# A change to a kernel

A Trainium2 kernel in raw Bass. Each change is traced through the code before it is run; then its result is given, and at the end why.

## The inputs

From the reference program:

~~~python
D_MODEL = 1024
BATCH = 1
SEQ = 512
DEPTH = 2
CTX_LEN = 256
GRID_W = 64
N_EVEN = (DEPTH + 1) // 2
N_ODD = DEPTH // 2
N_ADA = 9
D_FF = 2816
HY_WIDTH = 512
RG_WIDTH = 512
EV_IN = 3 * HY_WIDTH + 2 * RG_WIDTH
EV_MIX = HY_WIDTH + RG_WIDTH
HY_SHORT = 3
HY_EMB = 33
HY_BANDS = (HY_EMB - 1) // 2
HY_FILT_HIDDEN = 64
HY_TARGET = 1e-2
HY_DECAY_PCT_SHORT = 0.3
HY_DECAY_PCT_LONG = 1.5
HY_MAX_DECAY = math.log(HY_TARGET) / HY_DECAY_PCT_SHORT
HY_MIN_DECAY = math.log(HY_TARGET) / HY_DECAY_PCT_LONG
HY_SHIFT = 0.05
RG_CONV = 4
RG_PAD_L = 2
RG_PAD_R = 1
RG_BLOCKS = 8
RG_BLOCK_DIM = RG_WIDTH // RG_BLOCKS
RG_C = 8.0
MLA_HEADS = 16
MLA_Q_LORA = 768
MLA_KV_LORA = 256
MLA_NOPE = 64
MLA_ROPE = 32
MLA_V = 64
MLA_IN = MLA_Q_LORA + MLA_KV_LORA + MLA_ROPE
MLA_SCALE = (MLA_NOPE + MLA_ROPE) ** -0.5
ROPE_AXIS_PAIRS = MLA_ROPE // 4
ROPE_BASE = 10000.0
Q_BLOCK = 128
ALPHA = (2.0 * DEPTH) ** 0.25
BETA = (8.0 * DEPTH) ** -0.25
LN_EPS = 1e-6
RMS_EPS = 1e-6
~~~

The reference program's inputs, by name, type and shape:

~~~text
x: float32 [1, 512, 1024]
c: float32 [1, 1024]
ctx: float32 [1, 256, 1024]
c_ctx: float32 [1024]
ada_w: float32 [2, 1024, 9216]
ada_b: float32 [2, 9216]
ln_g: float32 [2, 3, 1024]
ln_b: float32 [2, 3, 1024]
ffn_w_in: float32 [2, 2, 1024, 5632]
ffn_w_out: float32 [2, 2, 2816, 1024]
ev_w_in: float32 [1, 1024, 2560]
ev_w_out: float32 [1, 1024, 1024]
hy_conv_w: float32 [1, 3, 1536]
hy_conv_b: float32 [1, 1536]
hy_filt_w1: float32 [1, 33, 64]
hy_filt_b1: float32 [1, 64]
hy_filt_w2: float32 [1, 64, 64]
hy_filt_b2: float32 [1, 64]
hy_filt_w3: float32 [1, 64, 1024]
hy_sin_freq: float32 [1, 2, 64]
hy_bias: float32 [1, 512]
rg_conv_w: float32 [1, 4, 512]
rg_conv_b: float32 [1, 512]
rg_a_w: float32 [1, 2, 8, 64, 64]
rg_a_b: float32 [1, 2, 512]
rg_x_w: float32 [1, 2, 8, 64, 64]
rg_x_b: float32 [1, 2, 512]
rg_lambda: float32 [1, 2, 512]
mla_w_in: float32 [1, 1024, 1056]
mla_q_norm: float32 [1, 768]
mla_kv_norm: float32 [1, 256]
mla_w_q_up: float32 [1, 768, 1536]
mla_w_kv_up: float32 [1, 256, 2048]
mla_w_out: float32 [1, 1024, 1024]
~~~

## The kernel

This version passes the check below. Parts that the changes do not touch are left out, as marked.

~~~python
import math
from contextlib import ExitStack
import numpy as np
import concourse.bass as bass
from concourse import mybir
P = 128
D = 1024
KC = D // P
LAT, CTX = 512, 256
TOK = LAT + CTX
SEGS = ((0, LAT), (LAT, CTX))
HALF = TOK // 2
# ... lines 13 to 16 left out
FI = FC // 2
# ... lines 18 to 33 left out
TB = TOK // P
# ... lines 35 to 48 left out
ADA_RING = 4
# ... lines 50 to 61 left out
def constants():
# ... lines 63 to 77 left out
    win = np.concatenate(win).reshape(TB, P, HY)
# ... lines 79 to 101 left out
def build(nc, A, out):
# ... lines 103 to 119 left out
    RAW = [sb(f"RAW{s}", [P, 1024]) for s in range(2)]
# ... lines 121 to 177 left out
    XIN = place("XIN", [P, TB, D])
# ... lines 179 to 185 left out
    FILT = place("FILT", [P, TB, 2, HY])
# ... lines 187 to 189 left out
    WINT = place("WINT", [P, TB, 2, HY])
# ... lines 191 to 215 left out
    SLAB, KFS, TMP = [], [], []
    for n in range(2):
        place = region(h_at + 24576 * n, h_at + 24576 * n + 12288)
        SLAB.append(place(f"SLAB{n}", [P, 1024]))
# ... lines 220 to 239 left out
    VALL = sb("VALL", [P, PAIRS, 2, TB, 2, VD], F32R, at=h_at)
# ... lines 241 to 255 left out
    PTH = [place(f"PTH{z}", [P, TB, 2 * P], F32R) for z in range(2)]
    PTL = [place(f"PTL{z}", [P, TB, 2 * P], F32R) for z in range(2)]
# ... lines 258 to 275 left out
    hi_done, lo_done = sem("hi_done"), sem("lo_done")
# ... lines 277 to 281 left out
    evac = sem("evac")
    ln_add, ln_sum, ln_var, ln_mu, ln_cen, ln_sq, ln_std, ln_rstd, ln_n, ln_h32, ln_x = (
        sem(f"ln_{n}") for n in ("add", "sum", "var", "mu", "cen", "sq", "std", "rstd", "n", "h32", "x"))
    flt_in, tab_in, kf_out = sem("flt_in"), sem("tab_in"), [sem(f"kf_out{n}") for n in range(2)]
    f_pe, f_sin, f_dve, f_win, f_filt, f_spec = (sem(f"f_{n}") for n in ("pe", "sin", "dve", "win", "filt", "spec"))
    spl = sem("spl")
    pad_zero, conv, mx_taken = sem("pad_zero"), sem("conv"), sem("mx_taken")
    ut_pe, ut_ok = sem("ut_pe"), sem("ut_ok")
    bd_zero, bd_in = sem("bd_zero"), [sem(f"bd_in{n}") for n in range(2)]
    gate_pe = sem("gate_pe")
    r_sig, r_exp, r_tanh, r_sqrt = (sem(f"r_{n}") for n in ("sig", "exp", "tanh", "sqrt"))
    r_in, r_sq, r_m, r_b, r_scan, r_y, y_rg = (sem(f"r_{n}") for n in ("in", "sq", "m", "b", "scan", "y", "y_rg"))
    slab_in, kfs_in = [sem(f"slab_in{n}") for n in range(2)], [sem(f"kfs_in{n}") for n in range(2)]
    inv_in = [sem(f"inv_in{n}") for n in range(1 + LB)]
    df_pe, df_y, inv_pe, y_hy, hy_t = (sem(n) for n in ("df_pe", "df_y", "inv_pe", "y_hy", "hy_t"))
    m_taken, mr_sq, mr_pe, mr_std, mr_rs, mr_n, mr_hi, mr_lo = (
        sem(f"m_{n}") for n in ("taken", "rms_sq", "rms_pe", "rms_std", "rms_rs", "rms_n", "rms_hi", "rms_lo"))
    rot_in, v_in, v_hi, v_lo, v_pe, v_th, v_tl, kr, krp = (
        sem(n) for n in ("rot_in", "v_in", "v_hi", "v_lo", "v_pe", "v_th", "v_tl", "kr", "krp"))
    wr_in, wk_in = [sem(f"wr_in{z}") for z in range(2)], sem("wk_in")
    wq_main, wq_swap, wq_ok, wk_hi, wk_ok = (sem(n) for n in ("wq_main", "wq_swap", "wq_ok", "wk_hi", "wk_ok"))
    q_pe, k_pe, q_rot, q_hi, q_lo, k_ev, k_hi, k_lo = (
        sem(n) for n in ("q_pe", "k_pe", "q_rot", "q_hi", "q_lo", "k_ev", "k_hi", "k_lo"))
    s_pe, s_max, s_nb, s_exp, s_inv, s_norm, t_pe, pt_hi, pt_lo, av_pe, o_tmp, o_add = (
        sem(n) for n in ("s_pe", "s_max", "s_nb", "s_exp", "s_inv", "s_norm", "t_pe", "pt_hi", "pt_lo", "av_pe", "o_tmp", "o_add"))
    g_hi, g_lo, g_mix, g_pe, g_p1, g_add = (sem(f"seven_{n}") for n in ("hi", "lo", "mix", "pe", "p1", "add"))
    t_mix, t_hi, t_lo = (sem(f"t_{n}") for n in ("mix", "hi", "lo"))
    och_hi, och_lo = sem("och_hi"), sem("och_lo")
    fin_x, fin_tr, fin_cp = sem("fin_x"), sem("fin_tr"), sem("fin_cp")
    h_hi, h_lo = sem("h_hi"), sem("h_lo")
    out_in = sem("out_in")
    count = dict(q=0, A=0, B=0, W=0, evac=0, g=0, gB=0, gs=0, ln=0, h=0, tr=0, ada=0, taken=0)
    class Counts:
        def __init__(self, q, A, B, W, evac, g, gB, gs, ln, h, tr, ada, taken):
            self.q, self.A, self.B, self.W, self.evac, self.g = q, A, B, W, evac, g
            self.gB, self.gs, self.ln, self.h, self.tr, self.ada, self.taken = gB, gs, ln, h, tr, ada, taken
    plan = {}
    def stage(name, **steps):
        plan[name] = Counts(**count)
        for k, v in steps.items():
            count[k] += v
    def ffn_plan(name, S, ada=0):
        stage(name, ada=ada, q=6 * FI, A=S * FI, B=S * FI, W=KC * S * FI, evac=KC * S * FI, g=FI, gB=FI - 1 + S, gs=S * FI)
    def ln_plan(name, S):
        stage(name, ln=S, h=KC * S)
    stage("vec", tr=VT)
    stage("x", tr=2 * KC)
    stage("ada_first", ada=ADA_FIRST)
    stage("h0", h=KC * 2)
    ffn_plan("ffn0", 2, ada=N_ADA - ADA_FIRST)
    ln_plan("ln0", 2)
    stage("ev_in", q=20, A=15, B=15, taken=40)
    stage("ev_out", q=8, A=6, B=3, W=3, evac=16)
    ln_plan("ln1", 2)
    ffn_plan("ffn1", 2, ada=N_ADA)
    ln_plan("ln2", 2)
    ffn_plan("ffn2", 2)
    ln_plan("ln3", 2)
    stage("mla_in", q=9, A=3 + 2 + 2, B=2 + 2)
    stage("mla_out", q=8, A=4, B=4, evac=8)
    ln_plan("ln4", 1)
    ffn_plan("ffn3", 1)
    stage("final", ln=1)
    def raw_slot(q):
        return q % 2
    def raw_value(q, i=0, halves=6):
        return 16 * (q // 2 + 1) + i * 8 * halves
    def ffn_halves(last):
        units = [("B", 0), ("A", 1), ("W", 0)]
        if last:
            units = [u for u in units if u != ("A", 1)]
        return [(s, d, h, 2 + 2 * n + h) for n, (s, d) in enumerate(units) for h in range(2)]
    EV_CHUNKS = [c for n in range(4) for c in (12 + n, 16 + n)] + [c for n in range(4) for c in (4 + n, 8 + n)] + [0, 1, 2, 3]
    MLA_COLS = [QL, QL + P, QL + KVL] + [P * n for n in range(QC_)]
    NF = LB + CB_
    RY0 = 1 + 3 + HC
    def gate_bank(s, v):
        return PS[6 + v][:, 0:LAT] if s == 0 else PS[6][:, CTX * v:CTX * v + CTX]
    def ut_tile(t):
        return UTL[:, t, :] if t < LB else UTC[:, t - LB, :]
# ... lines 362 to 368 stand in the diff
        src = raw[:, 0:KC * ROPE].rearrange("p (k n) -> p k n", k=KC)
        dst = t[:, 0:KC * 2 * ROPE].rearrange("p (k n) -> p k n", k=KC)
        halves = lambda x: x.rearrange("p k (a f j) -> p k a f j", a=2, f=2)
        return [(src, dst[:, :, 0:ROPE])] + [(halves(src)[:, :, :, 1 - f, :], halves(dst[:, :, ROPE:2 * ROPE])[:, :, :, f, :])
                                             for f in range(2)]
    RMS = [(KV, KVC, 0, LAT, KRS, KVL), (KV, KVC, LAT, CTX, KRS, KVL), (QC, QC_, 0, LAT, QRS, QL)]
    def SC_(s):
        return PSALL[:, 2 * (s % 2):2 * (s % 2) + 2, :].rearrange("p b n -> p (b n)")[:, 0:TOK]
    TR_ = PSALL[:, 4:6, :].rearrange("p b n -> p (b n)")[:, 0:TOK].rearrange("p (t n) -> p t n", t=TB)
    MAIN = [((0, 0, QD, 0),), ((0, 0, NOPE, NOPE), (NOPE, 0, ROPE, 0))]
    SPL_N = 2 + 5 + 14 + 5
    CONVS = [("rg", n) for n in range(HC)] + [("hy", c) for n in range(HC) for c in (4 + n, 8 + n)] + [("hy", n) for n in range(HC)]
    CONV_END = []
    for n, (kind, c) in enumerate(CONVS):
        CONV_END.append((CONV_END[-1] if n else 0) + (4 if kind == "rg" else 4 if 8 <= c else 3))
    UNITS = 2 * (FI - 2) - 1
    BLOCKS = {"ffn0": 0, "ffn1": 1, "ffn2": 2}
    def wide_q(name, kind, i):
        q = plan[name].q
        if isinstance(i, int) and i == 0:
            return q + {"B": 2, "A": 4, "W0": 6}[kind]
        if isinstance(i, int) and i == FI - 1:
            return q + 6 * i + {"W1": 1, "B": 2, "W0": 4, "W1L": 5}[kind] - 6 * i
        return q + {"B": 1, "W1": 3, "A": 4, "W0": 6}[kind]
    def seven(name, slot, i):
        return UNITS * BLOCKS[name] + 2 * (i - 2) + "AB".index(slot)
    def blocks_of(part):
        H = (HHI, HLO)[part]
        T = (TH_, TL_)[part]
        return {"11": lambda k: H[:, k, 0:HALF], "21": lambda k: H[:, 4 + k, 0:HALF], "22": lambda k: H[:, 4 + k, HALF:TOK],
                "T4": lambda k: H[:, k, HALF:TOK], "T1": lambda k: T[1][k // 2][:, k % 2, :],
                "T2": lambda k: T[2][k // 2][:, k % 2, :], "T3": lambda k: T[3][k // 2][:, k % 2, :]}
    def down_groups(S):
        if S == 1:
            return [(m, 0) for m in range(KC)]
        return [(m + d, s) for m in range(0, KC, 2) for s in range(2) for d in range(2)]
    def down_bank(m, s, S):
        if S == 1:
            return PS[(6, 7, 2, 5)[m % 4]][:, :]
        return PS[6 + m % 2][:, 0:LAT] if s == 0 else PS[5][:, CTX * (m % 2):CTX * (m % 2) + CTX]
    def last_evac(name, S, a, m):
        return plan[name].evac + KC * S * (FI - 1) + KC * a + m + 1
    LAST_CTX, LAST_LAT = (0, 1, 5, 2), (6, 7, 0, 1)
    def last_bank(s, m):
        return PS[(LAST_LAT if s == 0 else LAST_CTX)[m % 4]][:, 0:SEGS[s][1]]
    LN_PARTS = {"h0": 2, "ln0": 2, "ln1": 2, "ln2": 2, "ln3": 2, "ln4": 1, "final": 1}
    def h_slot(name, a, m):
        h = plan[name].h
        if LN_PARTS[name] == 2 and a == 0:
            return H32[:, m % 4 // 2, CTX * (m % 2):CTX * (m % 2) + CTX], (h + m - 3 if m >= 4 else h)
        first = h + KC * a
        return H32[:, m % 2, :], (first + m - 1 if m >= 2 else first)
    STAT_BANKS = {"ln0": (3, 4), "ln1": (7, 6), "ln2": (3, 4), "ln3": (3, 4), "ln4": (6,), "final": (0,)}
    def adds(name, a):
        s = ORDER[LN_PARTS[name]][a]
        return X_ADDED[s] - 1, sum(X_ADDED[t] - 1 for n in LN_PARTS for b, t in enumerate(ORDER[LN_PARTS[n]])
                                   if n != "h0" and plan[n].ln + b < plan[name].ln + a)
    def stat_bank(name, s):
        return PS[STAT_BANKS[name][s]][:, 0:SEGS[s][1]]
    block = stack.enter_context(nc.Block())
    @block.sync
    def _(sp):
        rows = {}
        for name, src in (("ada_b", A["ada_b"].rearrange("l (r n) -> (l r) n", n=P)),
                          ("c", A["c"].rearrange("a (r n) -> (a r) n", n=P)),
                          ("c_ctx", A["c_ctx"].rearrange("(r n) -> r n", n=P)),
                          ("ln_g", A["ln_g"].rearrange("l j (r n) -> (l j r) n", n=P)),
                          ("ln_b", A["ln_b"].rearrange("l j (r n) -> (l j r) n", n=P)),
                          ("hy_conv_w", A["hy_conv_w"].rearrange("l j (r n) -> (l j r) n", n=P)),
                          ("hy_conv_b", A["hy_conv_b"].rearrange("l (r n) -> (l r) n", n=P)),
                          ("hy_bias", A["hy_bias"].rearrange("l (r n) -> (l r) n", n=P)),
                          ("rg_conv_w", A["rg_conv_w"].rearrange("l j (r n) -> (l j r) n", n=P)),
                          ("rg_conv_b", A["rg_conv_b"].rearrange("l (r n) -> (l r) n", n=P)),
                          ("rg_a_b", A["rg_a_b"].rearrange("l j (r n) -> (l j r) n", n=P)),
                          ("rg_x_b", A["rg_x_b"].rearrange("l j (r n) -> (l j r) n", n=P)),
                          ("rg_lambda", A["rg_lambda"].rearrange("l j (r n) -> (l j r) n", n=P)),
                          ("mla_q_norm", A["mla_q_norm"].rearrange("l (r n) -> (l r) n", n=P)),
                          ("mla_kv_norm", A["mla_kv_norm"].rearrange("l (r n) -> (l r) n", n=P))):
            rows[name] = src
        for name, first, t, r, n in vec_pieces():
            sp.dma_start(VIN[r:r + n, t, :], rows[name][first:first + n, :]).then_inc(vin_in, 16)
        for n, src in enumerate((A["hy_filt_b1"][0], A["hy_filt_b2"][0], A["hy_sin_freq"][0, 0], A["hy_sin_freq"][0, 1])):
            sp.dma_start(FVEC[:, n:n + 1], src.rearrange("(p a) -> p a", a=1)).then_inc(flt_in, 16)
        for dst, src in ((FEATS, A["feats"]), (FW1, A["hy_filt_w1"][0]), (FW2, A["hy_filt_w2"][0]), (FW3, A["hy_filt_w3"][0])):
            sp.dma_start(dst[:, :], src).then_inc(flt_in, 16)
        for t in range(LAT // P):
            sp.dma_start(XIN[:, t, :], A["x"][0, t * P:(t + 1) * P, :]).then_inc(xin_in, 16)
        for t in range(CTX // P):
            sp.dma_start(XIN[:, LAT // P + t, :], A["ctx"][0, t * P:(t + 1) * P, :]).then_inc(xin_in, 16)
        sp.dma_start(WINT[:, :, :, :], A["win"]).then_inc(tab_in, 16)
        for b in range(LB):
            sp.dma_start(FWDL[:, b, :, :, :], A["fwd_l"][b]).then_inc(tab_in, 16)
        for b in range(CB_):
            sp.dma_start(FWDC[:, b, :, :, :], A["fwd_c"][b]).then_inc(tab_in, 16)
        def ffn_load(w_in, w_out, slot, u, half, q, i=0):
            if not (isinstance(i, int) and q + 6 * i < 2):
                sp.wait_ge(lo_done, q - 1 + 6 * i)
            dst = RAW[raw_slot(q)][:, :]
            if slot == "W":
                src = w_out[bass.ds((2 * u + half) * P, P), :]
            else:
                src = w_in.rearrange("(k p) (c n) -> p k c n", p=P, n=P)[
                    :, :, bass.ds(half * FC + 2 * u + (slot == "B"), 1), :].squeeze(2)
                dst = dst.rearrange("p (k n) -> p k n", k=KC)
            sp.dma_start(dst, src).then_inc(raw_in[raw_slot(q)], 16)
        def ffn(name, w_in, w_out):
            q0 = plan[name].q
            for half in range(2):
                ffn_load(w_in, w_out, "A", 0, half, q0 + half)
            def body(i, last=False):
                for slot, d, half, j in ffn_halves(last):
                    ffn_load(w_in, w_out, slot, i + d, half, q0 + j, i)
            with sp.Fori(0, FI - 1) as i:
                body(i)
            body(FI - 1, last=True)
        def wide(name, w_in, w_out):
            def unit_load(slot, u, q, i=0):
                for half in range(2):
                    ffn_load(w_in, w_out, slot, u, half, q + half, i)
            def rows_load(half, u, q, i=0):
                sp.wait_ge(lo_done, q - 1 + 6 * i)
                sp.dma_start(RAW[raw_slot(q)][:, :].rearrange("p (c n) -> p c n", c=2),
                             w_out.rearrange("(u c p) n -> p u c n", c=2, p=P)[:, bass.ds(u, 1), :, 512 * half:512 * half + 512]
                             .squeeze(1)).then_inc(raw_in[raw_slot(q)], 16)
            unit_load("A", 0, plan[name].q)
            unit_load("B", 0, wide_q(name, "B", 0))
            unit_load("A", 1, wide_q(name, "A", 0))
            rows_load(0, 0, wide_q(name, "W0", 0))
            with sp.Fori(1, FI - 1) as i:
                unit_load("B", i, wide_q(name, "B", i), i)
                rows_load(1, i - 1, wide_q(name, "W1", i), i)
                unit_load("A", i + 1, wide_q(name, "A", i), i)
                rows_load(0, i, wide_q(name, "W0", i), i)
            last = FI - 1
            rows_load(1, last - 1, wide_q(name, "W1", last), last)
            unit_load("B", last, wide_q(name, "B", last), last)
            rows_load(0, last, wide_q(name, "W0", last), last)
            rows_load(1, last, wide_q(name, "W1L", last), last)
        wide("ffn0", A["ffn_w_in"][0, 0], A["ffn_w_out"][0, 0])
        def proj_load(w, chunk, q):
            sp.wait_ge(lo_done, q - 1)
            sp.dma_start(RAW[raw_slot(q)][:, :].rearrange("p (k n) -> p k n", k=KC),
                         w.rearrange("(k p) (c n) -> p k c n", p=P, n=P)[:, :, chunk, :])\
                .then_inc(raw_in[raw_slot(q)], 16)
        for n, c in enumerate(EV_CHUNKS):
            proj_load(A["ev_w_in"][0], c, plan["ev_in"].q + n)
        def slab_load(n):
            k, b = FREQ[n]
            src = (A["fwd_l"][b] if k == 0 else A["fwd_c"][b]).rearrange("p t s f -> p (t s f)")
            sp.dma_start(forward_slab(n)[:, 0:src.shape[1]], src).then_inc(slab_in[n % 2], 16)
        def spectra_load(n):
            sp.dma_start(KFS[n % 2][:, :, :], KF[n]).then_inc(kfs_in[n % 2], 16)
        for n in range(2):
            sp.wait_ge(kf_out[n], 16 * NF // 2)
# ... lines 523 to 538 stand in the diff
        sp.dma_start(ISLAB[0][:, :].rearrange("p (f n) -> p f n", f=CB_),
                     A["inv_c"].rearrange("f p s t -> p f (s t)")).then_inc(inv_in[0], 16)
        for n in range(4, NF):
            sp.wait_ge(df_y, 4 * (n - 1))
            slab_load(n)
            spectra_load(n)
        for b in range(LB):
            sp.dma_start(ISLAB[1 + b][:, :].rearrange("p (s t) -> p s t", s=2), A["inv_l"][b]).then_inc(inv_in[1 + b], 16)
        for m in range(2, KC):
            proj_load(A["ev_w_out"][0], m, plan["ev_out"].q + m)
        wide("ffn1", A["ffn_w_in"][0, 1], A["ffn_w_out"][0, 1])
        wide("ffn2", A["ffn_w_in"][1, 0], A["ffn_w_out"][1, 0])
        w_in = A["mla_w_in"][0].rearrange("(k p) n -> p k n", p=P)
        for n, at in enumerate(MLA_COLS):
            q = plan["mla_in"].q + n
            sp.wait_ge(lo_done, q - 1)
            w = min(P, w_in.shape[2] - at)
            sp.dma_start(RAW[raw_slot(q)][:, 0:KC * w].rearrange("p (k n) -> p k n", k=KC), w_in[:, :, at:at + w])\
                .then_inc(raw_in[raw_slot(q)], 16)
            if n == 1:
                sp.wait_ge(evac, plan["ln2"].evac)
                for z in range(2):
                    sp.dma_start(ROT[z][:, :], A["rope"][z]).then_inc(rot_in, 16)
        wq = A["mla_w_q_up"][0].rearrange("(k p) (h n) -> p k h n", p=P, h=MH)
        wkv = A["mla_w_kv_up"][0].rearrange("(k p) (h t n) -> p k h t n", p=P, h=MH, t=2)
        sp.wait_ge(pe["A"], plan["mla_out"].A)
        sp.wait_ge(pe["B"], plan["mla_out"].B)
        for k in range(KVC):
            sp.dma_start(VRAW[:, k, :].rearrange("p (h n) -> p h n", h=MH), wkv[:, k, :, 1, :]).then_inc(v_in, 16)
        def query_load(h):
            if h >= 2:
                sp.wait_ge(wq_ok, h - 1)
            sp.dma_start(WRAW[h % 2][:, :, :], wq[:, :, h, :]).then_inc(wr_in[h % 2], 16)
        def key_load(i):
            if i >= 1:
                sp.wait_ge(wk_ok, i)
            for k in range(KVC):
                sp.dma_start(WKRAW[:, k, :, :], wkv[:, k, 2 * i:2 * i + 2, 0, :]).then_inc(wk_in, 16)
        sp.wait_ge(v_pe, 2 * TB)
        key_load(0)
        query_load(0)
        query_load(1)
        for m in range(2):
            proj_load(A["mla_w_out"][0], m, plan["mla_out"].q + m)
        for i in range(1, PAIRS):
            key_load(i)
            query_load(2 * i)
            query_load(2 * i + 1)
        for m in range(2, KC):
            proj_load(A["mla_w_out"][0], m, plan["mla_out"].q + m)
        ffn("ffn3", A["ffn_w_in"][1, 1], A["ffn_w_out"][1, 1])
        for t in range(LAT // P):
            sp.wait_ge(fin_cp, 2 * (t + 1))
            sp.dma_start(out[0, t * P:(t + 1) * P, :], OUT[:, t, :]).then_inc(out_in, 16)
        sp.wait_ge(out_in, 16 * (LAT // P))
    @block.gpsimd
    def _(pool):
        pool.memset(ID[:, :], 0.0).then_inc(const_ok, 1)
        pool.memset(ONES[:, :], 1.0).then_inc(const_ok, 1)
        pool.memset(EPS[:, :], LN_EPS).then_inc(const_ok, 1)
        pool.memset(SC[:, :, :], 0.0).then_inc(const_ok, 1)
        pool.memset(ZERO[:, :], 0.0).then_inc(const_ok, 1)
        pool.wait_ge(const_ok, 5)
        pool.affine_select(out=ID[:, :], in_=ID[:, :], compare_op=ALU.not_equal, fill=1.0, base=0,
                           pattern=[[-1, P]], channel_multiplier=1).then_inc(const_ok, 1)
        def ada_loads(l, n0, group, i=0):
            for k in range(KC):
                slot = k % ADA_RING
                if not (isinstance(i, int) and KC * (n0 + i) + k < ADA_RING):
                    pool.wait_ge(ada_used, KC * n0 + k - ADA_RING + 1 + KC * i)
                src = A["ada_w"][l, k * P:(k + 1) * P, :].rearrange("p (g n) -> p g n", n=D)[
                    :, bass.ds(group, 1), :].squeeze(1)
                pool.dma_start(ADA[slot][:, :], src).then_inc(ada_in[slot], 16)
        for g in range(ADA_FIRST):
            ada_loads(0, g, g)
        with pool.Fori(0, N_ADA - ADA_FIRST) as i:
            ada_loads(0, plan["ffn0"].ada, i + ADA_FIRST, i)
        def add_chunks(name, S, a, evicted):
            lo, n = SEGS[ORDER[S][a]]
            total, (count, done) = RSTD[:, lo:lo + n], adds(name, a)
# ... lines 619 to 702 left out
        pool.wait_ge(v_tl, 2 * TB)
# ... lines 704 to 736 left out
    def _(act):
# ... lines 738 to 755 left out
        def spectra_take(n):
            for v in range(2):
                act.wait_ge(f_pe, 2 + 2 * TB + 2 * n + v + 1)
# ... lines 759 to 773 left out
        def split_hi(slot, half, q, i, wait_pe):
# ... lines 775 to 777 left out
            act.activation(WHI[slot][:, 1024 * half:1024 * half + 1024], RAW[raw_slot(q)][:, :],
# ... lines 779 to 825 left out
        def wide(name, ada, nxt):
# ... lines 827 to 854 left out
            def raw_hi(n, q, i, taken):
                act.wait_ge(raw_in[raw_slot(q)], raw_value(q, i))
                act.wait_ge(*taken)
                act.activation(WSH[:, 0:2, :], RAW[raw_slot(q)][:, :].rearrange("p (a n) -> p a n", a=2),
# ... lines 859 to 863 left out
            def second_hi(n, q, i, taken):
                act.wait_ge(raw_in[raw_slot(q + 1)], raw_value(q + 1, i))
                act.wait_ge(*taken)
                act.activation(WSH[:, 6, :], RAW[raw_slot(q + 1)][:, 512:1024], ACT.Copy).then_inc(g_hi, 1)
            def unit(slot, i, rows, q, ada=False):
# ... lines 869 to 871 left out
                first, second = RAW[raw_slot(q)], RAW[raw_slot(q + 1)]
# ... lines 873 to 876 left out
                mix_hi(n, 1, 2, first, 0, (g_pe, 5 * v + 4)).then_inc(g_hi, 1)
# ... lines 878 to 883 left out
                mix_hi(n, 4, 5, first, 1, (pe[slot], used + 2)).then_inc(hi_done, 2)
# ... lines 885 to 912 left out
            first, second = RAW[raw_slot(q)], RAW[raw_slot(q + 1)]
            raw_hi(n, q, 1, (pe["A"], p.A + 4))
            mix_hi(n, 1, 2, first, 0, (pe["A"], p.A + 4)).then_inc(g_hi, 1)
# ... lines 916 to 919 left out
            mix_hi(n, 4, 5, first, 1, (pe["B"], p.B + 4)).then_inc(hi_done, 2)
# ... lines 921 to 947 left out
        def next_unit(name, slot):
            p, n = plan[name], "AB".index(slot)
            if name == "mla_in" and slot == "B":
                act.wait_ge(raw_in[raw_slot(p.q + 2)], raw_value(p.q + 2))
                act.wait_ge(pe["B"], p.B)
                for src, dst in KR_PARTS(RAW[raw_slot(p.q + 2)], WHI["B"]):
# ... lines 954 to 1003 left out
        def even_mixer():
# ... lines 1005 to 1036 left out
            for u in range(10):
# ... lines 1038 to 1050 left out
                if u == 9:
                    for t in range(TB):
# ... lines 1053 to 1098 left out
        def odd_mixer():
# ... lines 1100 to 1137 left out
            for t in range(2 * TB):
# ... lines 1139 to 1149 left out
            act.wait_ge(v_pe, 2 * TB)
# ... lines 1151 to 1241 left out
    def _(dve):
# ... lines 1243 to 1286 left out
        def split_lo(slot, half, q, i):
            dve.wait_ge(hi_done, q + 1 + 6 * i)
            cols = slice(1024 * half, 1024 * half + 1024)
            dve.tensor_tensor(WLO[slot][:, cols], RAW[raw_slot(q)][:, :], WHI[slot][:, cols].bitcast(F32),
                              ALU.subtract).then_inc(lo_done, 1)
        def next_unit(name, slot):
            q = plan[name].q + 2 * "AB".index(slot)
            if name == "mla_in" and slot == "B":
                dve.wait_ge(hi_done, q + 1)
                raw = RAW[raw_slot(q)]
# ... lines 1297 to 1304 left out
        for t in range(TB):
# ... lines 1306 to 1424 left out
        def ffn(name, S, j, ada, t0, then, nxt, tables=None):
# ... lines 1426 to 1518 left out
        def wide(name, j, ada, t0, then, nxt, tables=None):
# ... lines 1520 to 1588 left out
            def weights(q, i, n):
                first, second = RAW[raw_slot(q)], RAW[raw_slot(q + 1)]
                left, right = slice(0, 512), slice(512, 1024)
                def low_first():
                    dve.wait_ge(g_hi, 5 * n + 1)
                    dve.tensor_tensor(WSL[:, 0:2, :], first[:, :].rearrange("p (a n) -> p a n", a=2),
                                      WSH[:, 0:2, :].bitcast(F32), ALU.subtract).then_inc(g_lo, 1)
                def difference():
                    dve.wait_ge(raw_in[raw_slot(q + 1)], raw_value(q + 1, i))
                    dve.wait_ge(g_lo, 5 * n + 1)
                    dve.tensor_tensor(first[:, left], first[:, left], second[:, left], ALU.subtract).then_inc(g_mix, 1)
# ... lines 1600 to 1602 left out
                def low_difference():
                    dve.wait_ge(g_hi, 5 * n + 2)
                    dve.tensor_tensor(WSL[:, 2, :], first[:, left], WSH[:, 2, :].bitcast(F32), ALU.subtract).then_inc(g_lo, 1)
# ... lines 1606 to 1611 left out
                def mix_second():
                    dve.wait_ge(g_lo, 5 * n + 4)
                    dve.wait_ge(g_mix, 4 * n + 2)
                    dve.tensor_tensor(second[:, right], second[:, right], first[:, left], ALU.subtract).then_inc(g_mix, 1)
                def last_mix():
                    dve.wait_ge(g_mix, 4 * n + 3)
                    dve.tensor_tensor(first[:, right], first[:, right], second[:, right], ALU.subtract).then_inc(g_mix, 1)
# ... lines 1619 to 1621 left out
                def low_last():
                    dve.wait_ge(hi_done, q + 2 + 6 * i)
                    dve.tensor_tensor(WSL[:, 5, :], first[:, right], WSH[:, 5, :].bitcast(F32), ALU.subtract).then_inc(lo_done, 2)
# ... lines 1625 to 1700 left out
            def rebuild_mix(k):
                x, t = slice(2 * k, 2 * k + 2), TM_[2][k][:, :, :]
                first = seven(name, "A", FI - 1)
                dve.wait_ge(g_pe, 5 * first + 2)
# ... lines 1705 to 1846 left out
        def even_mixer():
# ... lines 1848 to 1857 left out
            def convolve(k, dst):
# ... lines 1859 to 1861 left out
                first = 0 if kind == "rg" else 1
                for t in range(taps):
                    src = PAD[k % 3][:, first + t:first + t + GT_]
# ... lines 1865 to 1939 left out
            def spectrum(n):
# ... lines 1941 to 1944 left out
                dve.wait_ge(df_pe, n + 1)
# ... lines 1946 to 2041 left out
        def odd_mixer():
# ... lines 2043 to 2082 left out
            for t in range(2 * TB):
# ... lines 2084 to 2157 left out
    def _(te):
# ... lines 2159 to 2208 left out
        def spectra(n):
            k, b = FREQ[n]
            T, blocks, t0 = (FWDL, LB, 0) if k == 0 else (FWDC, CB_, LB)
            if n < 2:
                te.wait_ge(f_win, 2 * TB)
            else:
                te.wait_ge(f_spec, 2 * (n - 1))
            te.wait_ge(f_filt, 2 * TB)
# ... lines 2217 to 2221 left out
        first, second = range(ADA_RING), range(ADA_RING, KC)
# ... lines 2223 to 2226 left out
        ada_products(0, first)
# ... lines 2228 to 2230 left out
        ada_products(1, first)
# ... lines 2232 to 2238 left out
        ada_products(2, first)
# ... lines 2240 to 2247 left out
        def product(out, parts, k_of, x_hi, x_lo, wait=None):
# ... lines 2249 to 2256 left out
        def sums(name, S, a, evicted, ms=None):
# ... lines 2258 to 2492 left out
                te.wait_ge(lo_done, q)
                for e in groups:
                    m, s = down_groups(2)[e]
                    if ada and e == 2:
                        ada_products(ada_n[0], range(ADA_RING, KC))
                    if ada and e == 5:
                        ada_columns(ada_n[0])
                    if taken and e == 10:
                        taken()
                    lo, n = SEGS[s]
                    before = {0: e - 3, 1: e - 2}[s]
                    if before > 0 and not (s == 1 and m % 2):
                        te.wait_ge(evac, p.evac + 2 * KC * i + before)
                    down_product(m, lo, n, down_bank(m, s, 2)).then_inc(pe["W"], 1)
            def early(i):
                def products():
                    te.wait_ge(mul["B"], p.gs + 2 * i)
                    ada_n[0] = p.ada + i - 1
                    ada_products(p.ada + i - 1, range(ADA_RING))
                return products
            def body(i, ada=False):
                up("A", i, wide_q(name, "A", 1) - 6, early(i) if ada else None)
                down(i - 1, range(0, 8), wide_q(name, "W0", 1) + 6 * i - 6 + 1, ada)
                up("B", i, wide_q(name, "B", 1), bias=p.ada + i if ada else None)
                down(i - 1, range(8, 16), wide_q(name, "W1", 1) + 6 * i + 1,
                     taken=lambda: te.wait_ge(g_add, 7 * seven(name, "B", i) + 6))
            first_pair(name, 2, ln, {"A": p.q, "B": p.q + 2}, {"A": 2 * P, "B": 2 * P}, {"A": 2, "B": 2})
            up_classic("A", 1, wide_q(name, "A", 0), early(1) if ada else None)
            down(0, range(0, 8), wide_q(name, "W0", 0) + 1, bool(ada))
            if ada:
                te.wait_ge(mod_ok, p.ada + 1)
            up_classic("B", 1, wide_q(name, "B", 1) + 6)
            down(0, range(8, 16), wide_q(name, "W1", 1) + 6 + 1, taken=lambda: te.wait_ge(mul["B"], p.gs + 4))
            if ada:
                with te.Fori(2, 1 + ada) as i:
                    body(i, ada=True)
            if 1 + ada < FI - 1:
                with te.Fori(max(2, 1 + ada), FI - 1) as i:
                    body(i)
            last = FI - 1
            up("A", last, wide_q(name, "A", 1) - 6)
            down(last - 1, range(0, 8), p.q + 6 * last + 1)
            down(last - 1, range(8, 16), wide_q(name, "W1", last) + 6 * last + 1)
            up_classic("B", last, wide_q(name, "B", last) + 6 * last, last=True)
            e0 = p.evac + 2 * KC * last
            te.wait_ge(glo["A"], p.g + FI)
            te.wait_ge(glo["B"], p.gB + FI)
            te.wait_ge(lo_done, p.q + 6 * FI)
            for m in range(KC):
                if m >= 4:
                    te.wait_ge(evac, e0 + m - 3)
                down_product(m, LAT, CTX, last_bank(1, m)).then_inc(pe["W"], 1)
            te.wait_ge(glo["B"], p.gB + FI + 1)
            for m in range(KC):
                if m >= 2:
                    te.wait_ge(evac, e0 + KC + max(0, m - 3))
                down_product(m, 0, LAT, last_bank(0, m)).then_inc(pe["W"], 1)
                if m == 0:
                    sums(then, 2, 0, lambda m: e0 + m + 1)
                if m == 4:
                    variance(then, 2, 0)
            sums(then, 2, 1, lambda m: e0 + KC + m + 1)
        def unit_product(name, slot, lo_at, half, s, order, wait=None, heads=None):
            lo, width = SEGS[s]
            b = 0 if slot == "A" else 3
            w = [t[slot][:, :].rearrange("p (s k n) -> p s k n", k=KC, s=2) for t in (WHI, WLO)]
            out = PS[b + half][:, 0:LAT] if s == 0 else PS[b + 2][:, CTX * half:CTX * half + CTX]
            te.wait_ge(lo_done, lo_at + half + 1)
            def moving(part, k):
                return heads[part][k][:, lo:lo + width] if heads else (HHI, HLO)[part][:, k, lo:lo + width]
            return product(out, [(w[0][:, half, k, :], w[1][:, half, k, :]) for k in order], None,
                           lambda k: moving(0, order[k]), lambda k: moving(1, order[k]),
                           (lambda k: wait(order[k], s)) if wait else None)
        def gates(n, s):
            c = n // 2
            te.wait_ge(bd_in[n % 2], 64 * (n // 2 + 1))
            te.wait_ge(conv, CONV_END[c])
            if n or s:
                te.wait_ge(r_sig, 4 * n + 2 * s)
            lo, w = GSEGS[s]
# ... lines 2573 to 2582 stand in the diff
                for c in range(HC):
                    at = GSEGS[s][0] + b * P
                    x = te.transpose(PS[t % 3][:, c * P:(c + 1) * P], U[:, c, at:at + P], ID[:, :])
                x.then_inc(ut_pe, 1)
        def even_in():
            p = plan["ev_in"]
            first_pair("ev_in", 2, "ln0", {"A": p.q, "B": p.q + 2}, {"A": 2 * P, "B": 2 * P}, {"A": 3, "B": 3})
            for u in range(2, 10):
                slot = "AB"[u % 2]
                te.wait_ge(mx_taken, 4 * (u - 1) + p.taken)
                for s in range(2):
                    for half in range(2):
                        x = unit_product("ev_in", slot, p.q + 2 * u, half, s, list(range(KC)))
                        if s == 0 or half == 1:
                            x.then_inc(pe[slot], 1)
                        if s == 0 and half == 0 or u < 9 and s == 1 and half == 0:
# ... lines 2599 to 2605 stand in the diff
                for s in range(2):
                    for half in range(2):
                        x = unit_product("ev_out", slot, p.q + 2 * n, half, s, order, ready if n == 0 and half == 0 else None)
                        if s == 0 or half == 1:
                            x.then_inc(pe[slot], 1)
            for n, slot in enumerate("AW"):
                te.wait_ge(evac, p.evac + 4 * (n + 1))
                for half in range(2):
                    x = unit_product("ev_out", slot, p.q + 4 + 2 * n, half, 1, order)
                x.then_inc(pe[slot], 1)
            context = lambda m: p.evac + (8 if m < 4 else m + 5)
            latent = lambda m: p.evac + (8 if m < 4 else m + 9)
            unit_product("ev_out", "A", p.q + 4, 0, 0, order).then_inc(pe["A"], 1)
            sums("ln1", 2, 0, context)
            unit_product("ev_out", "A", p.q + 4, 1, 0, order).then_inc(pe["A"], 1)
            variance("ln1", 2, 0)
            unit_product("ev_out", "W", p.q + 6, 0, 0, order).then_inc(pe["W"], 1)
            sums("ln1", 2, 1, latent, (0, 4, 5))
            unit_product("ev_out", "W", p.q + 6, 1, 0, order).then_inc(pe["W"], 1)
            sums("ln1", 2, 1, latent, (6, 7))
        def odd_out():
            p, order = plan["mla_out"], list(range(KC))
            for u in range(4):
                slot = "AB"[u % 2]
                if u >= 2:
                    te.wait_ge(evac, p.evac + 2 * (u - 1))
                for half in range(2):
                    wait = (lambda k, s: te.wait_ge(och_lo, k + 1)) if u == 0 and half == 0 else None
                    unit_product("mla_out", slot, p.q + 2 * u, half, 0, order, wait, (OHI, OLO)).then_inc(pe[slot], 1)
            sums("ln4", 1, 0, lambda m: p.evac + m + 1)
        def even_mixer():
            even_in()
            def forward(n):
                k, b = FREQ[n]
                blocks, t0 = (LB, 0) if k == 0 else (CB_, LB)
                te.wait_ge(slab_in[n % 2], 16 * (n // 2 + 1))
                te.wait_ge(ut_ok, TB)
                if n == 0:
                    te.wait_ge(r_sig, 8 * HC)
                if n >= 2:
                    te.wait_ge(df_y, 4 * (n - 1))
                for v in range(2):
                    for t in range(blocks):
                        at = (2 * t + v) * P
                        x = te.matmul(forward_bank(n, v), forward_slab(n)[:, at:at + P], ut_tile(t0 + t),
                                      start=(t == 0), stop=(t == blocks - 1))
                x.then_inc(df_pe, 1)
            for n in range(NF):
                forward(n)
            te.wait_ge(inv_in[0], 16)
            te.wait_ge(df_y, 4 * NF - 4)
            for c in range(HC):
                for b in range(CB_):
                    for v in range(2):
                        at = (2 * b + v) * CTX
                        x = te.matmul(PS[2 + c // 2][:, CTX * (c % 2):CTX * (c % 2) + CTX], (YC0[:, b, :], YC1[b][:, :])[v][:, c * P:(c + 1) * P],
                                      ISLAB[0][:, at:at + CTX], start=(b == 0 and v == 0), stop=(b == CB_ - 1 and v == 1))
                x.then_inc(inv_pe, 1)
            te.wait_ge(df_y, 4 * NF)
            te.wait_ge(mx_taken, 40)
            for c in range(HC):
                for b in range(LB):
                    te.wait_ge(inv_in[1 + b], 16)
                    for v in range(2):
                        x = te.matmul(PS[4 + c][:, :], YL[v][:, b, c * P:(c + 1) * P], ISLAB[1 + b][:, v * LAT:(v + 1) * LAT],
                                      start=(b == 0 and v == 0), stop=(b == LB - 1 and v == 1))
                x.then_inc(inv_pe, 1)
            def ready(k, s):
                if k >= HC:
                    te.wait_ge(y_rg, 2 * (k - HC + 1))
                else:
                    te.wait_ge(y_hy, HC * (1 - s) + k + 1)
            te.wait_ge(hy_t, 2 * NF + 2 * HC)
            even_out(ready)
        wide("ffn0", N_ADA - ADA_FIRST, "h0", "ln0")
        even_mixer()
        wide("ffn1", N_ADA, "ln1", "ln2")
        wide("ffn2", 0, "ln2", "ln3")
        def odd_mixer():
            p = plan["mla_in"]
# ... lines 2686 to 2709 left out
            for t in range(2 * TB):
# ... lines 2711 to 2751 left out
            def turn(g):
# ... lines 2753 to 2755 left out
                for t in range(TB):
                    x = te.transpose(TR_[:, t, :], PR[g % 2][:, t * P:(t + 1) * P], ID[:, :])
                x.then_inc(t_pe, 1)
            def outputs(e, n):
# ... lines 2760 to 2768 left out
                for t in range(TB):
                    x = te.matmul(out, VALL[:, h // 2, h % 2, t, :, :].rearrange("p a n -> p (a n)"), part[:, t, :],
                                  start=(n == 0 and t == 0), stop=(n == 1 and t == TB - 1))
# ... lines 2772 to 2837 left out
~~~

## The check

Each version is built for the chip and then run in the instruction-level simulator with its race detector on. The run must end, and the outputs must be finite and agree with the reference within bounds. A version can fail by a data race, a semaphore race, a deadlock, NaN or inf, wrong values, a read of memory that it has not written, or a refusal by the build. The simulator fills memory that was never written with NaN and refuses most reads of bytes that still belong to an earlier tile.

## Change 1, to the kernel above

~~~diff
--- before.py
+++ after.py
@@ -362,7 +362,9 @@
     def forward_bank(n, v):
         return PS[(6, 0)[n % 2] + v][:, :]
     def forward_slab(n):
-        return RAW[n] if n < 2 else SLAB[n % 2]
+        if n < 2:
+            return RAW[0][:, 512 * n:512 * n + 512]
+        return RAW[1] if n == 2 else SLAB[n % 2]
     FREQ = [(1, b) for b in range(CB_)] + [(0, b) for b in range(LB)]
     MLA_HALF = [0, 2, 3, 5, 7]
     def KR_PARTS(raw, t):
@@ -523,16 +525,18 @@
         sp.wait_ge(lo_done, plan["ev_out"].q)
         for n in range(2):
             slab_load(n)
+        sp.wait_ge(slab_in[0], 16)
+        slab_load(2)
         sp.wait_ge(pe["A"], plan["ev_out"].A)
         sp.wait_ge(pe["B"], plan["ev_out"].B)
         for n in range(2):
             spectra_load(n)
-        for n in range(2, 4):
-            sp.wait_ge(slab_in[n % 2], 16)
-            slab_load(n)
+        sp.wait_ge(slab_in[1], 16)
+        slab_load(3)
         for n in range(2, 4):
             sp.wait_ge(df_y, 4 * (n - 1))
             spectra_load(n)
+        sp.wait_ge(df_pe, 3)
         for m in range(2):
             proj_load(A["ev_w_out"][0], m, plan["ev_out"].q + m)
         sp.wait_ge(r_y, RY0 + 2 * HC)
@@ -2573,10 +2577,10 @@
             for v in range(2):
                 x = te.matmul(gate_bank(s, v), BD[n % 2][:, v, :], XC[:, c, lo:lo + w], start=True, stop=True)
             x.then_inc(gate_pe, 1)
-        def turned_product():
+        def turned_product(first, last):
             te.wait_ge(mx_taken, 4 * 9)
             te.wait_ge(conv, CONV_END[11])
-            for t in range(TB):
+            for t in range(first, last):
                 s, b = (0, t) if t < LB else (1, t - LB)
                 if t >= 3:
                     te.wait_ge(ut_ok, t - 2)
@@ -2599,7 +2603,9 @@
                             gates(u - 2, s)
                         if u == 9 and s == 0 and half == 1:
                             gates(u - 2, 1)
-                            turned_product()
+                            turned_product(0, 3)
+                        if u == 9 and s == 1 and half == 0:
+                            turned_product(3, TB)
         def even_out(ready):
             p, order = plan["ev_out"], [4, 5, 6, 7, 0, 1, 2, 3]
             for n, slot in enumerate("AB"):
~~~

### Trace

1. Hunks in order.
 - `forward_slab`: slabs 0 and 1 become the halves of `RAW[0]` (columns 0:512 and 512:1024), slab 2 becomes `RAW[1]`, and the rest stay `SLAB[n % 2]`.
 - Sync loads: `slab_load(2)` moves ahead of the `pe["A"]`/`pe["B"]` waits, behind `sp.wait_ge(slab_in[0], 16)`. Slab 3 stays behind those waits and `slab_in[1]`. A new `sp.wait_ge(df_pe, 3)` stands before the `ev_out` weight loads.
 - `turned_product(first, last)`: the loop over `t` takes bounds; it touches `PS[0..2]`, `ut_pe` and `ut_ok`.
 - `even_in`: tiles 0..2 are transposed after u=9, s=0, half=1; tiles 3..5 after u=9, s=1, half=0.

2. Shapes of the slabs. `FREQ` lists `CB_` context blocks first, then `LB` latent blocks. With CTX 256 and LAT 512 in blocks of 128, that is 2 and 4, so NF is 6. A context slab is `p t s f` with t=2, s=2, f=128, which is 512 columns. A latent slab is 1024.
 - n=0: the load fills `RAW[0][:, 0:512]`.
 - n=1: the load fills `RAW[0][:, 512:1024]`.
 - n=2: 1024 columns fill `RAW[1]`, declared `[P, 1024]`.
 - In `forward`, `at = (2 * t + v) * P` peaks at 384 for two blocks and at 896 for four, so every read stays in its own half or buffer.
 The view is an AP sliced a second time, as `PSALL[...]...[:, 0:TOK]` is elsewhere. It remains an SBUF operand starting at an aligned column and partition 0. Nothing is read outside what was loaded.

3. Is `RAW[1]` free when slab 2 lands, now that the pe waits come later? `sp.wait_ge(lo_done, plan["ev_out"].q)` precedes all these loads. The plan gives q = 66 + 20 = 86 there. All 86 earlier chunks have then had their low part taken, and `split_lo` itself follows `hi_done`, so the ScalarE read is over too. The pe waits protected the `SLAB` region, placed from `h_at`. Slab 2 no longer lives there, while slabs 3, 4 and 5 load after those waits. The move closes on `lo_done`.

4. Semaphore values of `slab_in`. Slab 0 brings `slab_in[0]` to 16; slab 2 is issued only after `sp.wait_ge(slab_in[0], 16)`, so its increments cannot help the wait for 16. TensorE waits for 16 at n=0 and 32 at n=2. Slab 4 comes after `df_y` 12, which follows forward 2 and therefore 32, giving 48 and the wait `16 * (4 // 2 + 1)` = 48. On the odd side, slab 1 gives 16, slab 3 follows `sp.wait_ge(slab_in[1], 16)`, and slab 5 follows `df_y` 16, hence forward 3 and its 32. The Trainium skill's page on DMA warns that two DMAs in flight on one semaphore can satisfy a wait early; here each pair is serialized.

5. Can the `ev_out` loads overwrite slabs still being read? `plan["ev_out"].q` is 86, so m=0 writes `RAW[0]` and m=1 writes `RAW[1]`.
 - `RAW[0]` holds slabs 0 and 1, read by forwards 0 and 1.
 - `RAW[1]` holds slab 2, read by forward 2.
 The existing last wait, `df_y` 8 for `spectra_load(3)`, would cover only forwards 0 and 1. The new `sp.wait_ge(df_pe, 3)` is met by the third `x.then_inc(df_pe, 1)`, attached to the last matmul of forward 2. The Trainium skill's page on TensorE says that matmuls complete in program order, so one increment on the last one covers all of that forward. Both buffers are released in time.

6. Does that wait close a cycle? Forward 2 needs `slab_in[0]` 32 (issued long before), `ut_ok` 6 and `df_y` 4. `df_y` 4 needs spectrum 0 and its `kfs_in`, whose load also precedes the wait. Spectrum 2's own load, `spectra_load(2)`, waits only for `df_y` 4 and comes earlier too. `df_y` 8 was already awaited on this queue in the passing order. Forward 2 needs none of the loads behind the new wait, so the queue always moves on.

7. Reuse of `SLAB`. Slab 3 goes to `SLAB[1]`. Slab 4 goes to `SLAB[0]`, now its first user, after the pe waits and `df_y` 12. Slab 5 goes to `SLAB[1]` after `df_y` 16, when spectrum 3 has finished with forward 3. The region sees fewer users than before, and any neighbours' timing is unaffected. Placement of `ISLAB` is left out, but these later loads have the same order relative to slabs 4 and 5.

8. The split transposes, by trip. At u=9 slot B is used, so `unit_product` writes `PS[3]`, `PS[4]` and, for s=1, `PS[5]`. Tiles go to `PS[t % 3]`, banks 0 to 2.
 - Call (0, 3): waits `mx_taken` 36, so the nine units 0..8 are taken, including u=8 in banks 0..2. No `ut_ok` wait applies; `ut_pe` reaches 3.
 - s=1, half=0: the product writes `PS[5][:, 0:256]`. Its earlier owner, u=7, is covered by the `mx_taken` 32 wait at the top of u=9.
 - Call (3, 6): t=3 waits `ut_ok` 1 for bank 0, t=4 waits 2, t=5 waits 3. `ut_pe` reaches 6.
 - s=1, half=1 follows and then increments `pe["B"]`.
 All six tiles run once, in order.

9. Could the copier of the tiles wait for u=9's context product before it copies tile 0, and so hang? The copy loop body is left out. In the older order all six transposes preceded both context products, and tiles 3..5 needed `ut_ok` 1..3. The only context-side increment, `if s == 0 or half == 1`, comes at half=1, still after every transpose. The new half=0 product adds no increment and waits only for `lo_done`, already met by its s=0 twin. So the dependency graph between the queues gains no edge that can loop.

10. Does a transpose between the two halves of `PS[5]` disturb accumulation? The half=0 group is complete before tile 3, and the transposes clear bits only in banks 0 to 2. The Trainium skill's page on PSUM limits the cleared zone to the bank written. Bank 5's reader waits for the half=1 increment, so no bank is shared between engines here. `x` inside `turned_product` is local, so the `pe` increments keep their targets.

11. Weighing. The riskiest new access is the `ev_out` load into `RAW[1]` over slab 2, and `sp.wait_ge(df_pe, 3)` orders it. The early slab 2 load rests on `lo_done`, and the split transposes keep bank and semaphore order. No fault was found; left-out lines leave a small residue. The forecast is that the check passes.

Verdict before the run: it passes the check (chance of passing: 92 in 100).

### Result

The version passed the check.

## Why change 1 passed

A near version failed with a data race:

~~~text
RaceCondition: Single-core race (core 0)
WRITE(RAW1_54) without proper synchronization with prior op READ(RAW1_54) which is PE instruction #4449, but this WRITE is only synchronized with PE instructions through #4448. The current op is SDMA packets on HWDGE queue of SP (qSPDynamicHW) engines 0,1,2,3,4,5,6,7,8,9,10,11,12,13,14,15 (#132 on engine 0).
Prior Instruction I-12709 :  PE Matmult wait:S[df_y]>=4 out=[dt.float32@PSALL_set+3072:[[4096, 128], [1, 512]]] in=[dt.float32@UTL_145_set:[[2048, 128], [1, 512]], dt.float32@RAW1_54_set:[[1024, 128], [1, 128]]] start_tensor_calc=True stop_tensor_calc=False tile_size=(128, 128) tile_position=(0, 0) 
[cut]
~~~

From that version to this one:

~~~diff
--- before.py
+++ after.py
@@ -537,4 +537,5 @@
             sp.wait_ge(df_y, 4 * (n - 1))
             spectra_load(n)
+        sp.wait_ge(df_pe, 3)
         for m in range(2):
             proj_load(A["ev_w_out"][0], m, plan["ev_out"].q + m)
~~~

The riskiest access is the `ev_out` weight load for m=1. `plan["ev_out"].q` is 86, so m=0 writes `RAW[0]` and m=1 writes `RAW[1]`. After the change `RAW[1]` holds slab 2, which `forward(2)` reads. The loop before the load ends on `df_y` 8, which covers forwards 0 and 1 only. The added `sp.wait_ge(df_pe, 3)` is met by the third `x.then_inc(df_pe, 1)`, on the last matmul of `forward(2)`; the Trainium skill's page on TensorE says matmuls complete in program order.

The near version differs by that one line. Its message names a DMA write to `RAW1_54` on the SP queue, against a PE read of the same buffer with `wait:S[df_y]>=4`. That is the first matmul of `forward(2)`: `4 * (n - 1)` is 4 at n=2, the output at fp32 element 3072 with its 512-column span fills bank 6 (3072 / 512 = 6), which is `forward_bank(2, 0)`, and the start flag is set. The write was ordered with PE only through the instruction before it. The load itself is m=1: its destination is `RAW[1]`, and the next load into that buffer, m=3, comes only after `df_y` 16. The deciding rule, that a buffer may be overwritten only after its last reader is ordered before the write, comes from the message.

The trace in hindsight. The forecast was right. Step 5 decided it: it named the `RAW[1]` overwrite, found `df_y` 8 too weak and closed it with `df_pe` 3. The near run confirms that pair. Recounted: q is 66 + 20 = 86, the `slab_in` waits run 16, 32, 48, and `mx_taken` is 32 then 36. Step 9 rested on the left-out copy loop and step 7 on the unprinted `ISLAB` placement; the pass settles the hang doubt for the simulator, and no chip run is shown.

To carry over. When a buffer gains a later reader, check that the wait before its next overwrite counts that last reader, and not only the readers the old wait covered.
